# A change to a kernel

A Trainium2 kernel in raw Bass. Each change is traced through the code before it is run; then its result is given, and at the end why.

## The inputs

From the reference program:

~~~python
D_MODEL = 1024
BATCH = 1
SEQ = 512
DEPTH = 2
PLE_DIM = 256
HEAD_DIM = 64
CHUNK = 128
A_HEADS = 4
A_WIDTH = A_HEADS * HEAD_DIM
B_HEADS = 6
B_WIDTH = B_HEADS * HEAD_DIM
RET_THETA = 10000.0
C_HEADS = 6
C_KV_HEADS = 2
C_GROUP = C_HEADS // C_KV_HEADS
C_WIDTH = C_HEADS * HEAD_DIM
C_KV_WIDTH = C_KV_HEADS * HEAD_DIM
WINDOW = 128
ROPE_THETA = 500000.0
ROPE_DIM = HEAD_DIM // 4
MIX_WIDTH = A_WIDTH + B_WIDTH + C_WIDTH
IN_SIZES = (A_WIDTH, A_WIDTH, B_WIDTH, B_WIDTH, B_WIDTH, B_WIDTH, C_WIDTH, C_KV_WIDTH, C_KV_WIDTH)
IN_WIDTH = 2 * A_WIDTH + 4 * B_WIDTH + C_WIDTH + 2 * C_KV_WIDTH
D_FF = ((8 * D_MODEL + 3 * 256 - 1) // (3 * 256)) * 256
EPS = 1e-6
NEG_INF = -1e30
kernel_name = 'hymba_style_gmlp_retention_swa_hybrid'
_drawn_inputs = setup_inputs
def setup_inputs(seed: int = 0) -> dict:
    key = jax.random.key(seed)
    ks = jax.random.split(key, 19)
    f32 = jnp.float32
    def nrm(k, shape, scale):
        return jax.random.normal(k, shape, f32) * scale
    def gain(k, shape):
        return 1.0 + 0.1 * jax.random.normal(k, shape, f32)
    return {
        'x': nrm(ks[0], (BATCH, SEQ, D_MODEL), 1.0),
        'p': nrm(ks[1], (DEPTH, BATCH, SEQ, PLE_DIM), 1.0),
        'norm_mix_pre': gain(ks[2], (DEPTH, D_MODEL)),
        'w_in': nrm(ks[3], (DEPTH, D_MODEL, IN_WIDTH), D_MODEL ** -0.5),
        'gmlp_ln_w': gain(ks[4], (DEPTH, A_WIDTH)),
        'gmlp_ln_b': nrm(ks[5], (DEPTH, A_WIDTH), 0.02),
        'gmlp_ws': nrm(ks[6], (DEPTH, A_HEADS, CHUNK, CHUNK), CHUNK ** -0.5),
        'gmlp_bs': 1.0 + nrm(ks[7], (DEPTH, A_HEADS, CHUNK), 0.1),
        'ret_gn_w': gain(ks[8], (DEPTH, B_WIDTH)),
        'attn_sinks': nrm(ks[9], (DEPTH, C_HEADS), 0.5),
        'w_out': nrm(ks[10], (DEPTH, MIX_WIDTH, D_MODEL), MIX_WIDTH ** -0.5),
        'norm_mix_post': gain(ks[11], (DEPTH, D_MODEL)),
        'norm_ffn_pre': gain(ks[12], (DEPTH, D_MODEL)),
        'w_ffn_in': nrm(ks[13], (DEPTH, D_MODEL, 2 * D_FF), D_MODEL ** -0.5),
        'w_ffn_out': nrm(ks[14], (DEPTH, D_FF, D_MODEL), D_FF ** -0.5),
        'norm_ffn_post': gain(ks[15], (DEPTH, D_MODEL)),
        'w_ple_gate': nrm(ks[16], (DEPTH, D_MODEL, D_MODEL), D_MODEL ** -0.5),
        'w_ple_proj': nrm(ks[17], (DEPTH, PLE_DIM, D_MODEL), PLE_DIM ** -0.5),
        'ple_norm': gain(ks[18], (DEPTH, D_MODEL)),
    }
def setup_inputs(seed=0):
    import zlib
    import numpy as np
    out = dict(_drawn_inputs(seed))
    spreads = {}
    factors = {'gmlp_ln_b': 6.022, 'attn_sinks': 3.251}
    for name, (base, spread) in spreads.items():
        noise = np.random.default_rng([zlib.crc32(name.encode()), seed]).standard_normal(out[name].shape)
        drawn = base * np.exp(spread * noise) if base else spread * noise
        out[name] = jnp.asarray(drawn.astype(out[name].dtype))
    for name, factor in factors.items():
        out[name] = (out[name] * factor).astype(out[name].dtype)
    return out
~~~

## The kernel

This version passes the check below. Parts that the changes do not touch are left out, as marked.

~~~python
import numpy as np
import concourse.bass as bass
from concourse import mybir
F32 = mybir.dt.float32
F32R = mybir.dt.float32r
BF16 = mybir.dt.bfloat16
I32 = mybir.dt.int32
ALU = mybir.AluOpType
ACT = mybir.ActivationFunctionType
AX = mybir.AxisListType
P = 128
D = 1024
S = 512
TILES = S // P
KD = D // P
HD = 64
A_HEADS = 4
B_HEADS = 6
C_HEADS = 6
C_KV = 2
BW = B_HEADS * HD
# ... lines 22 to 31 left out
GROUPS = {
    "ckv": (2 * AW + 5 * BW, 256),
    "cq": (2 * AW + 4 * BW, BW),
    "bk": (2 * AW + BW, BW),
    "bq": (2 * AW, BW),
    "bv": (2 * AW + 2 * BW, BW),
    "a": (0, 2 * AW),
    "bg": (2 * AW + 3 * BW, BW),
}
GNAMES = list(GROUPS)
def plan_strips():
    strips = []
    for g, (_, width) in GROUPS.items():
        n = 1 if width == 256 else 2
        strips += [("in", g, i) for i in range(n)]
    strips += [("out", None, i) for i in (3, 2, 1, 0)]
    strips += [("ffn", None, j) for j in range(FCH)]
    strips += [("fo", None, i) for i in range(FCH // 2)]
    strips += [("ple", None, 0)]
    return strips
STRIPS = plan_strips()
NS = len(STRIPS)
SIDX = {s: i for i, s in enumerate(STRIPS)}
F0 = SIDX[("ffn", None, 0)]
FO0 = SIDX[("fo", None, 0)]
FAST = range(PLAIN, FCH)
NF = len(FAST)
LAST = FCH - 1
def slot_of(g):
    layer, s = divmod(g, NS)
    return (layer * (NS - NF + 1) + (s if s < FO0 else s - NF + 1)) % SLOTS
def plan_products():
    order = []
    for j in FAST:
        order += [(1, j), (5, j), (6, j)]
        order += [(7, j - 1)] if j > PLAIN else []
        order += [(3, j), (2, j)]
        order += [(4, j - 1)] if j > PLAIN else []
    return order + [(7, LAST), (4, LAST)]
PRODUCTS = plan_products()
OPERANDS = ["A11", "A12", "S1", "S3", "A22", "S2", "S4"]
LEFT = {1: "A11", 2: "A12", 3: "S4", 4: "A22", 5: "S1", 6: "S2", 7: "S3"}
RIGHT = {1: (0, 0), 2: (1, 0), 3: (1, 1)}
GATE = [1, 5, 6, 3, 7, 2, 4]
GLEFT = {1: "A11", 2: "A12", 3: "S4", 4: "A22", 5: "S1", 6: "S2", 7: "S3"}
GRIGHT = {1: "B11", 2: "B21", 3: "B22", 4: "T4", 5: "T1", 6: "T2", 7: "T3"}
USED_BY = {left: p for p, left in LEFT.items()}
COMBOS = ["S1", "S2", "S4", "S3"]
LOWS = ["A11", "S1", "S2", "S4"]
def plan_mixers():
    at = {}
    def put(u, *e):
        at.setdefault(u, []).append(e)
# ... lines 85 to 92 stand in the diff
        put(41 + c, "gmlp_v", c)
        put(42 + c, "gmlp_n", c)
    for c in range(TILES):
        put(48 + c, "ret_norm", c)
        put(50 + c, "ret_yT", c)
    return at
def plan_schedule(depth):
    ev = []
    strips = {kind: [s for s in STRIPS if s[0] == kind] for kind, _, _ in STRIPS}
    ins, o, f, fo = (strips[kind] for kind in ("in", "out", "ffn", "fo"))
    ple = ("ple", None, 0)
    layer = 0
    def add(*e, lay=None):
        ev.append((layer if lay is None else lay, e))
    def mm(strip, m, lay=None):
        add("mm", strip, m, lay=lay)
    def close(strip):
        add("conv", SIDX[strip] + SLOTS)
    def tail(pair, renew, after):
        for m in range(TILES):
            mm(pair[0], m)
            if m >= 1:
                add(*renew, m - 1)
            if m >= 2:
                add("T", after, m - 2)
                if m == TILES - 1 and after == "ffn":
                    add("hraw", 0)
                    close(pair[0])
            if m >= 1 and after == "ffn":
                add("pre", after, m - 1)
            mm(pair[1], m)
            if after == "gate" and m == 1:
                add("ghi", "T1")
                add("glo", "T1")
    for e in (("T", "mix", 0), ("conv", 0), ("mm", ins[0], 0), ("T", "mix", 1), ("pre", "mix", 0), ("T", "mix", 2),
              ("evac", ins[0], 0), ("pre", "mix", 1), ("mm", ins[0], 1), ("T", "mix", 3), ("conv", 1), ("pre", "mix", 2),
              ("evac", ins[0], 1), ("mm", ins[0], 2), ("pre", "mix", 3), ("mm", ins[0], 3), ("evac", ins[0], 2),
              ("conv", 2), ("mm", ins[1], 0), ("evac", ins[0], 3), ("mm", ins[1], 1)):
        add(*e)
    close(ins[0])
    for layer in range(depth):
        at = plan_mixers()
        u = 4
# ... lines 136 to 183 left out
        for j in FAST:
            add("step", j)
# ... lines 186 to 324 left out
for _n, _w in (("ident", P), ("rcos", 128), ("rsin", 128), ("scos", 32), ("ssin", 32), ("lowT", P),
# ... lines 326 to 329 left out
def build_trunk(nc, depth, x_in, p_t, pre_mix, w_in, ln_w, ln_b, ws_t, bs_t, gn_w, sinks, w_out,
# ... lines 331 to 370 left out
    bg = place("bg", [P, TILES, BW], F32, 80)
    bv = place("bv", [P, TILES, BW], F32, 86)
    bk = place("bk", [P, TILES, BW], F32, 92)
    bq = place("bq", [P, TILES, BW], F32, 98)
# ... lines 375 to 377 left out
    ptl = [place(f"ptl{i}", [P, C_HEADS, P], F32, (113, 64)[i]) for i in range(2)]
    ptu = [place(f"ptu{i}", [P, C_HEADS, P], F32, (116, 54)[i]) for i in range(2)]
    cq = [place(f"cq{i}", [P, BW], F32, 113 + 1.5 * i) for i in range(2)]
    ck = place("ck", [P, TILES, P], F32, 116)
    rope_x = place("rope_x", [P, BW], F32, 119)
    rope_a = place("rope_a", [P, BW], F32, 120.5)
    rope_b = place("rope_b", [P, BW], F32, 122)
    ret_oc = bq
    ret_y = bk
    ret_sq = place("ret_sq", [P, BW], F32, 120.5)
# ... lines 388 to 420 left out
    def T_(name):
        a, b = TABLE_COLS[name]
        return tab[:, a:b]
# ... lines 424 to 457 left out
    def sem(name):
        sems[name] = nc.alloc_semaphore(name)
        return sems[name]
# ... lines 461 to 463 left out
    ident_loaded = sem("ident_loaded")
    consts_loaded = sem("consts_loaded")
    params_loaded = sem("params_loaded")
    ws_loaded = sem("ws_loaded")
    post_w_loaded = sem("post_w_loaded")
    pre_w_loaded = sem("pre_w_loaded")
    mix_col_loaded = sem("mix_col_loaded")
    ple_w_loaded = sem("ple_w_loaded")
    p_loaded = sem("p_loaded")
    stored = sem("stored")
    x_first = sem("x_first")
    first_raw = [sem(f"first_raw{i}") for i in range(2)]
    first_hi = sem("first_hi")
    still_zero = sem("still_zero")
    first_lo = sem("first_lo")
    hi_ready = sem("hi_ready")
    lo_ready = sem("lo_ready")
    mm_done = sem("mm_done")
    x_T = sem("x_T")
    h_hi_ready = sem("h_hi_ready")
    h_lo_ready = sem("h_lo_ready")
    post_sq = sem("post_sq")
    post_r = sem("post_r")
    x_new = sem("x_new")
    ple_ready = sem("ple_ready")
    pre_sq = sem("pre_sq")
    pre_r = sem("pre_r")
    xn_ready = sem("xn_ready")
    evac_act = sem("evac_act")
    evac_dve = sem("evac_dve")
    ck_roped = sem("ck_roped")
    cq_roped = sem("cq_roped")
    b_roped = sem("b_roped")
    v_summed = sem("v_summed")
    v_ready = sem("v_ready")
    state_zero = sem("state_zero")
    swa_T = sem("swa_T")
    swa_cT = sem("swa_cT")
    swa_cur = sem("swa_cur")
    swa_S = sem("swa_S")
    swa_prev = sem("swa_prev")
    swa_m = sem("swa_m")
    swa_exp = sem("swa_exp")
    swa_PT = sem("swa_PT")
    swa_PTm = sem("swa_PTm")
    pt_masked0 = sem("pt_masked0")
    pt_copied1 = sem("pt_copied1")
    pt_copied0 = sem("pt_copied0")
    dv_ready = sem("dv_ready")
    swa_pn = sem("swa_pn")
    ret_T = sem("ret_T")
    ret_kqT = sem("ret_kqT")
    ret_sc = sem("ret_sc")
    ret_scm = sem("ret_scm")
    ret_o = sem("ret_o")
    ret_kv = sem("ret_kv")
    ret_state = sem("ret_state")
    ret_oread = sem("ret_oread")
    ret_v = sem("ret_v")
    ret_r = sem("ret_r")
    ret_yr = sem("ret_yr")
    y_T = sem("y_T")
    y_hi_ready = sem("y_hi_ready")
    y_lo_ready = sem("y_lo_ready")
    ws_ready = sem("ws_ready")
    gm_v = sem("gm_v")
    gm_r = sem("gm_r")
    gm_vn = sem("gm_vn")
    gm_mix = sem("gm_mix")
    gm_ya = sem("gm_ya")
    silu_ready = sem("silu_ready")
    prod_ready = sem("prod_ready")
    h_raw_ready = sem("h_raw_ready")
    t_raw = sem("t_raw")
    t_hi = sem("t_hi")
    t_lo = sem("t_lo")
    st_mm = sem("st_mm")
    st_comb = sem("st_comb")
    st_hi = sem("st_hi")
    st_lo = sem("st_lo")
    st_one = sem("st_one")
    st_two = sem("st_two")
    st_five = sem("st_five")
    st_v = sem("st_v")
    st_c12 = sem("st_c12")
    st_c22 = sem("st_c22")
    st_silu1 = sem("st_silu1")
    st_silu2 = sem("st_silu2")
    st_mid1 = sem("st_mid1")
    st_mid2 = sem("st_mid2")
    mid_hi_ready = sem("mid_hi_ready")
    mid_lo_ready = sem("mid_lo_ready")
    p_hi_ready = sem("p_hi_ready")
    p_lo_ready = sem("p_lo_ready")
# ... lines 558 to 583 left out
    for layer, e in schedule:
        if e[0] in ("swa_o", "ret_yT", "gmlp_yT"):
# ... lines 586 to 589 left out
    def t_count(layer, stage, m, half=1):
        return 2 * order_T.index((layer, stage, m)) + half + 1
    order_h = [(*t, half) for t in order_T for half in range(2) if t[1] != "gate" or t[2] < 2 or half]
    def h_count(layer, stage, m, half=1):
# ... lines 594 to 602 left out
    def g_count(layer, p, t=1):
# ... lines 604 to 651 left out
        layer, stage, m = order_post[n - 1]
# ... lines 653 to 676 left out
    def operand(layer, name, j, n=512):
# ... lines 678 to 708 left out
        layer, (kind, name, i) = g // NS, STRIPS[g % NS]
# ... lines 710 to 720 left out
        kind, name, _ = STRIPS[g % NS]
# ... lines 722 to 730 left out
        kind, name, i = STRIPS[g % NS]
# ... lines 732 to 740 left out
    def swa_bank(c, g):
        return banks[4 + 2 * (c % 2) + g]
    def ret_y_bank(c):
        return banks[7] if c < TILES - 1 else banks[5]
    with nc.Block() as block:
# ... lines 746 to 820 left out
        def _(pe):
# ... lines 822 to 963 left out
            def block_of(layer, strip, m):
# ... lines 965 to 970 left out
                elif kind == "out":
# ... lines 972 to 976 left out
                    need = {2: ("ret_yT", m), 3: ("swa_o", m), 1: ("ret_yT", m), 0: ("gmlp_yT",)}[i]
# ... lines 978 to 998 left out
            def transposes(layer, stage, m):
# ... lines 1000 to 1011 left out
                for half in range(2):
# ... lines 1013 to 1016 left out
                    for k in range(4):
                        kk = 4 * half + k
                        last = pe.transpose(t_bank(layer, stage, m, half)[:, k * P:(k + 1) * P],
                                            src[:, kk * P:(kk + 1) * P], T_("ident"))
# ... lines 1021 to 1029 left out
            for layer, e in schedule:
# ... lines 1031 to 1037 left out
                elif kind == "step":
                    j = e[1]
                    for p, i in PRODUCTS[PRODUCTS.index((1, j)):PRODUCTS.index((1, j + 1) if j < LAST else (7, LAST))]:
                        product(layer, p, i)
                elif kind == "last7":
                    product(layer, 7, LAST)
                elif kind == "last4":
                    product(layer, 4, LAST)
                elif kind == "prod":
                    gate_product(layer, e[1], e[2:] or (0, 1))
                elif kind == "swa_T":
                    c = e[1]
                    pe.wait_ge(ck_roped, layer * TILES + c + 1)
                    pe.wait_ge(cq_roped, layer * TILES + c + 1)
                    if c > 1:
                        pe.wait_ge(swa_cT, layer * TILES + c - 1)
                    for j in range(3):
                        pe.transpose(banks[6 + c % 2][:, j * P:(j + 1) * P], cq[c % 2][:, j * P:(j + 1) * P],
                                     T_("ident"))
                    pe.transpose(banks[6 + c % 2][:, 3 * P:4 * P], ck[:, c, :],
                                 T_("ident")).then_inc(swa_T, 1)
                elif kind in ("swa_cur", "swa_prev"):
                    c = e[1]
                    k0 = c if kind == "swa_cur" else c - 1
                    if k0 < 0:
                        continue
                    if kind == "swa_cur":
                        pe.wait_ge(swa_cT, layer * TILES + (TILES if c else 1))
                        if c >= 2:
                            pe.wait_ge(y_lo_ready, y_count(layer, ("swa_o", c - 2)))
                    else:
                        pe.wait_ge(swa_S, layer * TILES + c + 1)
                    for j in range(3):
                        for g in range(2):
                            last = pe.matmul(swa_bank(c, g)[:, j * P:(j + 1) * P],
                                             cT[rows(g), j, ts(c)], cT[rows(g), 3, ts(k0)],
                                             start=True, stop=True, skip_group_check=True)
                    last.then_inc(swa_cur if kind == "swa_cur" else swa_prev, 1)
                elif kind == "swa_PT":
                    c = e[1]
                    pe.wait_ge(swa_pn, layer * TILES + c + 1)
                    for hh in range(C_HEADS):
                        last = pe.transpose(swa_bank(c, hh // 3)[:, (hh % 3) * P:(hh % 3 + 1) * P],
                                            prob[c % 2][:, hh, :], T_("ident"))
                    last.then_inc(swa_PT, 1)
                elif kind == "swa_o":
                    c = e[1]
                    pe.wait_ge(swa_PTm, layer * TILES + c + 1)
                    if c:
                        pe.wait_ge(pt_copied0, layer * (TILES - 1) + c)
                        pe.wait_ge(dv_ready, layer * (TILES - 1) + c)
                    pairs = ([(ptu[c % 2], cv[:, c - 1, :, :]), (ptl[c % 2], dv[:, c % 2, :, :])] if c
                             else [(ptl[0], cv[:, 0, :, :])])
                    for i, (probs, values) in enumerate(pairs):
                        for g in range(2):
                            last = pe.matmul(swa_bank(c, 1)[rows(g), 0:BW], values[:, g, :],
                                             probs[:, 3 * g:3 * g + 3, :], start=(i == 0),
                                             stop=(i == len(pairs) - 1), skip_group_check=True)
                    last.then_inc(y_T, 1)
                elif kind == "ret_T":
                    c = e[1]
                    pe.wait_ge(b_roped, layer * 2 * TILES + TILES + c + 1)
                    if c:
                        pe.wait_ge(ret_oread, layer * TILES + c)
                        pe.wait_ge(ret_state, layer * 3 + c)
                    else:
                        pe.wait_ge(y_lo_ready, y_count(layer, ("swa_o", 2)))
                    for i, src in enumerate((bk, bq)):
                        for j in range(3):
                            last = pe.transpose(banks[4 + i][:, j * P:(j + 1) * P],
                                                src[:, c, j * P:(j + 1) * P], T_("ident"))
                    last.then_inc(ret_T, 1)
                elif kind == "ret_sc":
                    c = e[1]
                    pe.wait_ge(ret_kqT, layer * TILES + c + 1)
                    for j in range(3):
                        for g in range(2):
                            last = pe.matmul(banks[4 + g][:, j * P:(j + 1) * P], kqT[rows(g), 0, j, :],
                                             kqT[rows(g), 1, j, :], start=True, stop=True,
                                             skip_group_check=True)
                    last.then_inc(ret_sc, 1)
                elif kind == "ret_o":
                    c = e[1]
                    pe.wait_ge(ret_scm, layer * TILES + c + 1)
                    pe.wait_ge(v_ready, layer * TILES + c + 1)
                    if c:
                        pe.wait_ge(ret_state, layer * 3 + c)
                    for j in range(3):
                        if c:
                            pe.matmul(banks[4][:, j * P:(j + 1) * P], kqT[:, 1, j, :], state[:, j, :],
                                      start=True, stop=False, skip_group_check=True)
                        for g in range(2):
                            cols = slice(j * P + g * HD, j * P + (g + 1) * HD)
                            last = pe.matmul(banks[4][:, cols], scm[:, g, j, :], bv[:, c, cols],
                                             start=(c == 0), stop=True, skip_group_check=True)
                    last.then_inc(ret_o, 1)
# ... lines 1134 to 1139 left out
                elif kind == "ret_yT":
                    c = e[1]
                    pe.wait_ge(ret_yr, layer * TILES + c + 1)
                    if c == 0:
                        pe.wait_ge(y_lo_ready, y_count(layer, ("swa_o", 3)))
                    elif c < TILES - 1:
                        pe.wait_ge(y_lo_ready, y_count(layer, ("ret_yT", c - 1)))
                    for k in range(3):
                        last = pe.transpose(ret_y_bank(c)[:, k * P:(k + 1) * P], ret_y[:, c, k * P:(k + 1) * P],
                                            T_("ident"))
# ... lines 1150 to 1160 left out
                elif kind == "gmlp_yT":
                    pe.wait_ge(gm_ya, layer + 1)
                    for k in range(2):
                        for c in range(TILES):
                            last = pe.transpose(banks[6 + k][:, c * P:(c + 1) * P],
                                                uv[:, c, k * P:(k + 1) * P], T_("ident"))
                        last.then_inc(y_T, 1)
        @block.scalar
        def _(act):
# ... lines 1170 to 1174 left out
            def y_split(layer, e, bank, dst):
                n = y_count(layer, e)
                act.wait_ge(y_T, n)
                act.activation(dst, bank, ACT.Copy).then_inc(y_hi_ready, 1)
            def conv(g, both=(0, 1)):
# ... lines 1180 to 1190 left out
                for j in both:
# ... lines 1192 to 1200 left out
                    for i, (cols, col) in enumerate(in_parts(g, j)):
# ... lines 1202 to 1205 left out
                        last = act.activation(w_hi[slot_of(g)][:, j * n + cols.start:j * n + cols.stop],
                                              raw[q % RAWS][:, cols], ACT.Copy,
# ... lines 1208 to 1215 left out
            def pre(layer, stage, m):
# ... lines 1217 to 1230 left out
                act.activation(t_pre[n % 2], ss_pre[n % 2], ACT.Copy, bias=EPS).then_inc(pre_t, 1)
            def split_T(layer, stage, m, halves=(0, 1)):
                for half in halves:
# ... lines 1234 to 1236 left out
                    act.activation(dst, src, ACT.Copy).then_inc(h_hi_ready, 1)
            def copy_T(layer, m):
# ... lines 1239 to 1241 left out
                for half in range(2):
                    act.wait_ge(x_T, t_count(layer, "gate", m, half))
                    last = act.activation(raw_m[:, half, :, :],
                                          banks[2 * m + half][:, :].rearrange("p (k t) -> p k t", k=4), ACT.Copy)
                last.then_inc(h_copied, 1)
            def hi_op(layer, name):
                if name[0] == "S":
# ... lines 1249 to 1252 left out
                    last = act.activation(hi, whole, ACT.Copy)
                else:
# ... lines 1255 to 1264 left out
                    for hi, whole, _ in right(layer, name):
                        last = act.activation(hi, whole, ACT.Copy)
                last.then_inc(g_hi, 1)
            def hi_gate(layer, j):
# ... lines 1269 to 1271 left out
                act.activation(operand(layer, "A11", j, 2 * 512)[0], raw[q % RAWS][:, :],
                               ACT.Copy).then_inc(hi_ready, 1)
            def hi_up(layer, j):
# ... lines 1275 to 1277 left out
                act.activation(operand(layer, "A22", j)[0], raw[q % RAWS][:, 512:1024],
                               ACT.Copy).then_inc(hi_ready, 1)
            def hi_combo(layer, name, j):
                act.wait_ge(st_comb, 4 * (nth(layer, j) - 1) + COMBOS.index(name) + 1)
                hi, _, whole = operand(layer, name, j)
                act.activation(hi, whole, ACT.Copy).then_inc(st_hi, 1)
            for layer, e in schedule:
# ... lines 1285 to 1299 left out
                elif kind == "keep":
# ... lines 1301 to 1307 left out
                    for t in range(2):
                        act.wait_ge(g_mm, g_count(layer, p, t))
                        dst = g_bank(2, t)[:, :] if p == 1 else kept[p][:, t, :]
                        last = act.activation(dst, g_bank(p, t)[:, :], ACT.Copy)
# ... lines 1312 to 1314 left out
                elif kind == "hraw":
                    m = e[1]
                    for half in range(2):
                        act.wait_ge(h_lo_ready, h_count(layer, "ffn", m, half))
                        act.activation(h_raw[:, half, :, m * P:(m + 1) * P],
                                       banks[2 * m + half][:, :].rearrange("p (k t) -> p k t", k=4),
                                       ACT.Copy).then_inc(h_raw_ready, 1)
                elif kind == "Tc":
                    for i in range(4):
                        act.wait_ge(t_raw, 8 * layer + 5 + i)
                        act.activation(T_hi[:, i, :, :], T_sum[:, i, :, :], ACT.Copy).then_inc(t_hi, 1)
# ... lines 1326 to 1329 left out
                elif kind == "step":
# ... lines 1331 to 1341 left out
                    act.activation(one[:], st_bank(1, j)[:, 0:256], ACT.Copy).then_inc(st_one, 1)
# ... lines 1343 to 1345 left out
                    act.activation(five[j % 2][:], st_bank(5, j)[:, 0:256], ACT.Copy).then_inc(st_five, 1)
# ... lines 1347 to 1351 left out
                    act.activation(two[:], st_bank(6, j)[:, 0:256], ACT.Copy).then_inc(st_two, 1)
# ... lines 1353 to 1369 left out
                elif kind == "split":
# ... lines 1371 to 1377 left out
                    act.activation(mid_hi(k), mid[:, k, :].rearrange("p (h t) -> p h t", h=2),
                                   ACT.Copy).then_inc(mid_hi_ready, 1)
                elif kind == "post":
# ... lines 1381 to 1398 left out
                    if stage == "ffn" and m == 0:
                        act.wait_ge(p_loaded, 16 * (layer + 1))
                        act.activation(p_hi[:], p_raw[:], ACT.Copy).then_inc(p_hi_ready, 1)
                elif kind == "pre":
                    pre(layer, e[1], e[2])
                elif kind == "aside":
                    act.wait_ge(ple_ready, (layer + 1) * TILES)
                    act.wait_ge(g_mm, g_count(layer, 7))
                    act.activation(banks[7][:, 256:512], g_bank(4, 1)[:, 256:512], ACT.Copy).then_inc(g_aside, 1)
# ... lines 1408 to 1418 left out
                        act.wait_ge(g_half, layer + 1)
                    for t in e[2:] or (0, 1):
                        src = kept[5][:, t, :] if p == 7 else g_bank(p, t)[:, :]
                        parts = halves_of(layer, p, t)
                        for i, cols in enumerate(parts):
                            if len(parts) == 2 and i == 0:
                                act.wait_ge(g_first, 1)
                            elif p in (2, 4):
                                act.wait_ge(g_mm, g_count(layer, p, t))
                            if i:
                                src = banks[7][:, :]
                            act.activation(sig[p][:, t, cols], src[:, cols], ACT.Sigmoid).then_inc(g_sig, 1)
                elif kind == "mid":
                    j = e[1]
                    act.wait_ge(mm_done, mm_count(layer, ("ffn", None, j), 1))
                    if j or layer:
                        act.wait_ge(prod_ready, layer * PLAIN + j)
                    if j == 0:
                        act.wait_ge(gm_vn, (layer + 1) * TILES)
                    act.activation(silu_g[:], banks[2 * (j % 4)][:, :], ACT.Silu).then_inc(silu_ready, 1)
                elif kind == "swa_T":
                    c = e[1]
                    act.wait_ge(swa_T, layer * TILES + c + 1)
                    act.activation(cT[:, :, c * P:(c + 1) * P],
                                   banks[6 + c % 2][:, :].rearrange("p (k t) -> p k t", k=4),
                                   ACT.Copy).then_inc(swa_cT, 1)
                elif kind == "swa_cur":
                    c = e[1]
                    act.wait_ge(swa_cur, layer * TILES + c + 1)
                    if c >= 2:
                        act.wait_ge(swa_PT, layer * TILES + c - 1)
                    for g in range(2):
                        last = act.activation(prob[c % 2][:, 3 * g:3 * g + 3, :],
                                              swa_bank(c, g)[:, 0:BW].rearrange("p (h t) -> p h t", h=3),
                                              ACT.Copy)
                    last.then_inc(swa_S, 1)
                elif kind == "swa_prev":
                    c = e[1]
                    act.wait_ge(swa_m, layer * TILES + c + 1)
                    for hh in range(C_HEADS):
                        act.activation(prob[c % 2][:, hh, :], prob[c % 2][:, hh, :], ACT.Exp, scale=HD ** -0.5,
                                       bias=negm[c % 2][:, hh:hh + 1], accum_out=psum_k[c % 2][:, hh:hh + 1])
                    act.activation(esink[c % 2], dsink[c % 2], ACT.Exp).then_inc(swa_exp, 1)
                elif kind == "swa_PT" and e[1]:
                    c = e[1]
# ... lines 1464 to 1475 stand in the diff
                    act.wait_ge(ret_T, layer * TILES + c + 1)
                    for i in range(2):
                        last = act.activation(kqT[:, i, :, :],
                                              banks[4 + i][:, 0:BW].rearrange("p (k t) -> p k t", k=3),
                                              ACT.Copy)
                    last.then_inc(ret_kqT, 1)
                elif kind == "ret_o":
                    c = e[1]
                    act.wait_ge(ret_o, layer * TILES + c + 1)
                    act.activation(ret_oc[:, c, :], banks[4][:, 0:BW], ACT.Copy)
                    if c or layer:
                        act.wait_ge(ret_v, layer * TILES + c)
                    act.activation(ret_sq[:], banks[4][:, 0:BW], ACT.Square).then_inc(ret_oread, 1)
                elif kind == "ret_yT":
                    c = e[1]
                    y_split(layer, e, ret_y_bank(c)[:, 0:BW].rearrange("p (k t) -> p k t", k=3),
                            y_hi[:, 2:5, c * P:(c + 1) * P])
                elif kind == "gmlp_yT":
                    n = y_count(layer, e)
                    for k in range(2):
                        act.wait_ge(y_T, n - 1 + k)
                        act.activation(y_hi[:, k, :], banks[6 + k][:, :], ACT.Copy).then_inc(y_hi_ready, 1)
                elif kind in ("mm", "evac") and e[1][0] == "in":
                    _, strip, m = e
                    name = strip[1]
                    if (kind == "evac") != (layer == 0 and name == "ckv"):
                        continue
                    if strip != group_final(name) or name not in ACT_EVAC:
                        continue
                    act.wait_ge(mm_done, mm_count(layer, strip, m))
                    if name == "ckv":
                        act.wait_ge(pre_r, pre_count(layer, "mix", m))
                        act.activation(ck[:, m, :], banks[m][:, 0:P], ACT.Copy, scale=r_mix[m])
                        act.activation(cv[:, m, :, 0:HD], banks[m][:, P:2 * P].rearrange("p (g d) -> p g d", g=2),
                                       ACT.Copy, scale=r_mix[m]).then_inc(evac_act, 1)
                    elif name == "cq":
                        if m >= 2:
                            act.wait_ge(swa_T, layer * TILES + m - 1)
                        act.activation(cq[m % 2][:].rearrange("p (j g d) -> p g j d", j=3, g=2),
                                       banks[m][:, 0:BW].rearrange("p (g j d) -> p g j d", j=3, g=2),
                                       ACT.Copy, scale=r_mix[m]).then_inc(evac_act, 1)
                    elif name == "bv":
                        act.activation(bv[:, m, :], banks[m][:, 0:BW], ACT.Copy).then_inc(evac_act, 1)
                    elif name == "bg":
                        act.activation(bg[:, m, :], banks[m][:, 0:BW], ACT.Silu, scale=r_mix[m]).then_inc(evac_act, 1)
                    else:
                        if m == 0:
                            act.wait_ge(swa_prev, (layer + 1) * 3)
# ... lines 1524 to 1526 left out
        def _(pool):
            steps = [0]
            def step(ins):
# ... lines 1530 to 1535 left out
            def pre(layer, stage, m):
# ... lines 1537 to 1545 left out
                if stage == "mix":
# ... lines 1547 to 1550 left out
                    pool.tensor_scalar(s_v[m], T_("ks")[:, h], r_mix[m], r_mix[m], ALU.mult, ALU.mult)
                    step(pool.tensor_scalar(s_o[m], T_("qs")[:, h], r_mix[m], None, ALU.mult))
            for layer, e in schedule:
# ... lines 1554 to 1566 left out
                elif kind == "swa_cur" and e[1] == 0:
# ... lines 1568 to 1574 left out
                elif kind == "mm" and e[1] == group_final("bv"):
# ... lines 1576 to 1578 left out
                    step(pool.tensor_scalar(v_shift[m], v_sum[m], -1.0 / HD, None, ALU.mult))
                    pool.wait_ge(evac_act, evac(layer, "bv", m)[1])
                    step(pool.tensor_tensor(v, v, v_shift[m][:, :, None].to_broadcast([P, 6, HD]), ALU.add))
                    pool.tensor_tensor(v, v, s_v[m][:, :, None].to_broadcast([P, 6, HD]), ALU.mult).then_inc(v_ready, 1)
                elif kind == "ret_o":
# ... lines 1584 to 1589 left out
                    step(pool.tensor_tensor(rvt, rvar[c], s_o[c], ALU.mult))
                    step(pool.tensor_tensor(rvt, rvt, s_o[c], ALU.mult))
                    step(pool.tensor_scalar(rvt, rvt, 1.0 / HD, EPS, ALU.mult, ALU.add))
                    step(pool.tensor_tensor(rr, rvt, half_neg, ALU.pow))
                    step(pool.tensor_tensor(rr, rr, s_o[c], ALU.mult))
                    pool.tensor_tensor(oc, oc, rr[:, :, None].to_broadcast([P, 6, HD]), ALU.mult).then_inc(ret_r, 1)
                elif kind == "swa_cur":
                    c = e[1]
                    pool.wait_ge(evac_act, evac(layer, "ckv", c)[1])
                    if c > 2:
                        pool.wait_ge(y_T, y_count(layer, ("swa_o", c - 2)))
                    pool.tensor_tensor(dv[:, c % 2, :, :], cv[:, c, :, :], cv[:, c - 1, :, :],
                                       ALU.subtract).then_inc(dv_ready, 1)
                elif kind == "gmlp_v":
# ... lines 1604 to 1609 left out
                    step(pool.tensor_scalar(gvt, gvar, 1.0 / HD, EPS, ALU.mult, ALU.add))
                    pool.tensor_tensor(gr[e[1] % 2], gvt, half_neg[:, 0:A_HEADS], ALU.pow).then_inc(gm_r, 1)
                elif kind == "gmlp_n":
# ... lines 1613 to 1618 left out
                    step(pool.tensor_tensor(vch, vch, gr[m % 2][:, :, None].to_broadcast([P, A_HEADS, HD]), ALU.mult))
                    step(pool.tensor_tensor(vn[:, m, :], vn[:, m, :], lnw[:], ALU.mult))
                    pool.tensor_tensor(vn[:, m, :], vn[:, m, :], lnb[:], ALU.add).then_inc(gm_vn, 1)
        @block.vector
        def _(dve):
            counts = {}
            def done(ins, signal):
                counts[signal.name] = counts.get(signal.name, 0) + 1
                ins.then_inc(signal, 1)
                return signal, counts[signal.name]
# ... lines 1629 to 1631 left out
            def step(ins):
# ... lines 1633 to 1635 left out
            def conv(g, both=(0, 1)):
# ... lines 1637 to 1639 left out
                for j in both:
# ... lines 1641 to 1645 left out
                    for i, (cols, col) in enumerate(in_parts(g, j)):
# ... lines 1647 to 1654 left out
                        else:
                            last = dve.scalar_tensor_tensor(out=lo[:, cols], in0=raw[q % RAWS][:, cols],
                                                            scalar=col, in1=hi[:, cols],
                                                            op0=ALU.mult, op1=ALU.subtract)
                    done(last, lo_ready)
            def pre(layer, m):
# ... lines 1661 to 1666 left out
                for c in (slice(0, 512), slice(512, D)):
                    done(dve.scalar_tensor_tensor(out=xn[(xn_count(layer, m) - 1) % 2][:, c], in0=x[:, m, c],
                                                  scalar=r_pre[n % 2], in1=pre_w[:, c],
                                                  op0=ALU.mult, op1=ALU.mult), xn_ready)
            def rope_full(layer, which, m):
                dst = (bk, bq)[which]
                xr = banks[m][:, 0:BW].rearrange("p (h s d) -> p h s d", h=6, s=2)
                ar = rope_a[:].rearrange("p (h s d) -> p h s d", h=6, s=2)
                br = rope_b[:].rearrange("p (h s d) -> p h s d", h=6, s=2)
                cos = T_("rcos")[:, m * 32:(m + 1) * 32][:, None, None, :].to_broadcast([P, 6, 2, 32])
                sin = T_("rsin")[:, m * 32:(m + 1) * 32][:, None, None, :].to_broadcast([P, 6, 2, 32])
                landed(spent.get("rope"))
                dve.tensor_tensor(ar, xr, cos, ALU.mult)
                landed(done(dve.tensor_tensor(br, xr, sin, ALU.mult), evac_dve))
# ... lines 1681 to 1683 left out
            def rope_part(buf, n, m, signal):
# ... lines 1685 to 1688 left out
                cos = T_("scos")[:, m * 8:(m + 1) * 8][:, None, None, :].to_broadcast([P, n, 2, 8])
                sin = T_("ssin")[:, m * 8:(m + 1) * 8][:, None, None, :].to_broadcast([P, n, 2, 8])
                dve.tensor_tensor(ar, xr, cos, ALU.mult)
                step(dve.tensor_tensor(br, xr, sin, ALU.mult))
                dve.tensor_tensor(xr[:, :, 0, :], ar[:, :, 0, :], br[:, :, 1, :], ALU.subtract)
                spent["rope"] = done(dve.tensor_tensor(xr[:, :, 1, :], ar[:, :, 1, :], br[:, :, 0, :], ALU.add), signal)
            def y_split(layer, e, bank, hi, lo):
                dve.wait_ge(y_hi_ready, y_count(layer, e))
                done(dve.tensor_tensor(lo, bank, hi.bitcast(F32), ALU.subtract), y_lo_ready)
            def mask3(ap):
                return ap[:, None, :].to_broadcast([P, 3, P])
# ... lines 1700 to 1794 left out
            def mid1(layer, j):
                dve.wait_ge(st_mm, st_count(layer, 4, j))
                dve.wait_ge(st_silu1, nth(layer, j))
                done(dve.tensor_tensor(mid[:, j, 0:256], silu_g[:, j % 2 * 256:j % 2 * 256 + 256],
                                       st_bank(4, j)[:, 0:256], ALU.mult), st_mid1)
# ... lines 1800 to 1804 left out
            def mid2(layer, j):
                dve.wait_ge(st_silu2, nth(layer, j))
                landed(combos["C22"])
                done(dve.tensor_tensor(mid[:, j, 256:512], silu_u[:], five[j % 2][:], ALU.mult), st_mid2)
            for layer, e in schedule:
# ... lines 1810 to 1859 left out
                elif kind == "step":
# ... lines 1861 to 1908 left out
                elif kind == "post":
# ... lines 1910 to 1922 left out
                    for half in range(2):
                        c = slice(half * 512, half * 512 + 512)
                        dst = ple_n[:, m, c] if stage == "ple" else upd[:, c]
                        last = dve.scalar_tensor_tensor(out=dst, in0=banks[2 * m + half][:, :],
                                                        scalar=r_post[n % 2], in1=wrow[:, c],
                                                        op0=ALU.mult, op1=ALU.mult)
                    if stage == "ple":
                        done(last, ple_ready)
                    else:
# ... lines 1932 to 1935 left out
                        else:
                            step(last)
# ... lines 1938 to 1945 left out
                elif kind == "gated" and e[1] in (3, 7):
# ... lines 1947 to 1950 left out
                    step(dve.tensor_tensor(sig[p][:], sig[p][:], ple_n[:, m0:m0 + 2, part], ALU.mult))
                    both = x[:, m0:m0 + 2, part]
                    done(dve.tensor_tensor(both, both, sig[p][:], ALU.add), g_half if p == 3 else g_late)
                elif kind == "gated":
                    p = e[1]
                    n = 8 * layer + 2 * (3, 7, 2, 4).index(p)
                    m0, block = g_block(p)
                    for t in e[2:] or (0, 1):
                        m = m0 + t
                        for i, cols in enumerate(halves_of(layer, p, t)):
                            dve.wait_ge(g_sig, n + t + i + 1)
                            s = sig[p][:, t, cols]
                            part = slice(block.start + cols.start, block.start + cols.stop)
                            step(dve.tensor_tensor(s, s, ple_n[:, m, part], ALU.mult))
                            done(dve.tensor_tensor(x[:, m, part], x[:, m, part], s, ALU.add),
                                 last_x if ends(layer, m) else x_new)
                elif kind == "mid":
                    j = e[1]
                    dve.wait_ge(silu_ready, layer * PLAIN + j + 1)
                    done(dve.tensor_tensor(mid[:, j, :], silu_g[:], banks[2 * (j % 4) + 1][:, :],
                                           ALU.mult), prod_ready)
                elif kind == "swa_prev":
                    c = e[1]
                    dve.wait_ge(swa_S, layer * TILES + c + 1)
                    if c == 0:
                        dve.wait_ge(params_loaded, 16 * 5 * (layer + 1))
                        dve.wait_ge(consts_loaded, 16)
                        landed(spent.get("nsnk"))
                        spent["nsnk"] = done(dve.tensor_scalar(nsnk, snk, -1.0, None, ALU.mult), dve_step)
                    else:
                        dve.wait_ge(swa_prev, layer * 3 + c)
                    o = c % 2
                    for g in range(2):
                        old = (swa_bank(c, g)[:, 0:BW].rearrange("p (h t) -> p h t", h=3) if c
                               else neg_big[:, :, None].to_broadcast([P, 3, P]))
                        last = dve.copy_predicated(prob[o][:, 3 * g:3 * g + 3, :], mask3(later_m[:]), old)
                    step(last)
                    step(dve.tensor_reduce(mx[o], prob[o][:], AX.X, ALU.max))
                    step(dve.scalar_tensor_tensor(out=negm[o], in0=mx[o], scalar=-(HD ** -0.5), in1=nsnk,
                                                  op0=ALU.mult, op1=ALU.min))
                    done(dve.tensor_tensor(dsink[o], snk, negm[o], ALU.add), swa_m)
                elif kind == "swa_norm":
                    c = e[1]
                    o = c % 2
                    dve.wait_ge(swa_exp, layer * TILES + c + 1)
                    step(dve.tensor_tensor(rl[o], psum_k[o], esink[o], ALU.add))
# ... lines 1997 to 2003 stand in the diff
                        if g and c:
                            dve.wait_ge(pt_copied1, layer * (TILES - 1) + c)
# ... lines 2006 to 2014 stand in the diff
                    dve.wait_ge(ret_sc, layer * TILES + c + 1)
                    for g in range(2):
                        last = dve.tensor_tensor(scm[:, g, :, :],
                                                 banks[4 + g][:, 0:BW].rearrange("p (h t) -> p h t", h=3),
                                                 mask3(T_("lowT")), ALU.mult)
                    done(last, ret_scm)
                elif kind == "ret_o":
                    c = e[1]
                    if c < TILES - 1:
                        dve.wait_ge(ret_kv, layer * 3 + c + 1)
                        if c == 0:
                            dve.wait_ge(state_zero, layer + 1)
                        landed(spent.get("state"))
                        for r in (slice(0, HD), slice(HD, P)):
                            st = state[r, :, r]
                            kv = banks[5][:, 0:BW].rearrange("p (j e) -> p j e", j=3)[r, :, r]
                            last = dve.tensor_tensor(st, st, kv, ALU.add)
                        spent["state"] = done(last, ret_state)
                    dve.wait_ge(ret_oread, layer * TILES + c + 1)
                    done(dve.tensor_reduce(rvar[c], heads(ret_sq[:], 6), AX.X, ALU.add), ret_v)
                elif kind == "ret_norm":
                    c = e[1]
                    dve.wait_ge(evac_act, evac(layer, "bg", c)[1])
                    dve.wait_ge(ret_r, layer * TILES + c + 1)
                    done(dve.tensor_tensor(ret_y[:, c, :], ret_oc[:, c, :], bg[:, c, :], ALU.mult), ret_yr)
                elif kind == "ret_yT":
                    c = e[1]
                    y_split(layer, e, ret_y_bank(c)[:, 0:BW].rearrange("p (k t) -> p k t", k=3),
                            y_hi[:, 2:5, c * P:(c + 1) * P], y_lo[:, 2:5, c * P:(c + 1) * P])
                elif kind == "gmlp_v":
                    m = e[1]
                    dve.wait_ge(evac_act, evac(layer, "a", m)[1])
                    v = heads(uv[:, m, AW:2 * AW], A_HEADS)
                    step(dve.tensor_reduce(gmu, v, AX.X, ALU.add))
                    step(dve.tensor_scalar(gmu, gmu, 1.0 / HD, None, ALU.mult))
                    step(dve.tensor_tensor(heads(vn[:, m, :], A_HEADS), v,
                                           gmu[:, :, None].to_broadcast([P, A_HEADS, HD]), ALU.subtract))
                    step(dve.tensor_tensor(vsq[:], vn[:, m, :], vn[:, m, :], ALU.mult))
                    if m or layer:
                        dve.wait_ge(gm_r, layer * TILES + m)
                    done(dve.tensor_reduce(gvar, heads(vsq[:], A_HEADS), AX.X, ALU.add), gm_v)
                elif kind == "gmlp_mix":
                    dve.wait_ge(gm_mix, layer + 1)
# ... lines 2058 to 2064 left out
                    done(dve.tensor_tensor(u, u, vn[:], ALU.mult), gm_ya)
# ... lines 2066 to 2091 left out
def heads_in_pairs(w):
    low = AW + BW
# ... lines 2094 to 2127 left out
~~~

## The check

Each version is built for the chip and then run in the instruction-level simulator with its race detector on. The run must end, and the outputs must be finite and agree with the reference within bounds. A version can fail by a data race, a semaphore race, a deadlock, NaN or inf, wrong values, a read of memory that it has not written, or a refusal by the build. The simulator fills memory that was never written with NaN and refuses most reads of bytes that still belong to an earlier tile.

## Change 1, to the kernel above

~~~diff
--- before.py
+++ after.py
@@ -85,8 +85,23 @@
     for c in range(TILES):
         put(10 + c, "swa_T", c)
         u = (13, 18, 23, 28)[c]
-        for step, name in zip((0, 1, (2, 1, 2, 2)[c], 5, 7), ("swa_cur", "swa_prev", "swa_norm", "swa_PT", "swa_o")):
-            put(u + step, name, c)
+        put(u, "swa_cur", c)
+        if c > 1:
+            put(u, "swa_copy", c - 1)
+        if c:
+            put(u + (1 if c < 3 else 2), "swa_yhi", c - 1)
+        put(u + 1, "swa_prev", c)
+        if c:
+            put(u + (1 if c < 2 else 2), "swa_ylo", c - 1)
+        put(u + (2, 1, 2, 2)[c], "swa_norm", c)
+        put(u + 5, "swa_PT", c)
+        put(u + 5, "swa_mask", c)
+        if c == TILES - 1:
+            put(u + 5, "swa_copy", c)
+        put(u + 7, "swa_o", c)
+        if c == TILES - 1:
+            put(u + 7, "swa_yhi", c)
+            put(u + 7, "swa_ylo", c)
         u = (33, 37, 41, 45)[c]
         for step, name in zip((0, 2, 3), ("ret_T", "ret_sc", "ret_o")):
             put(u + step, name, c)
@@ -1464,12 +1479,14 @@
                     act.wait_ge(swa_PT, layer * TILES + c + 1)
                     act.activation(ptu[c % 2][:, 3:6, :], swa_bank(c, 1)[:, 0:BW].rearrange("p (h t) -> p h t", h=3),
                                    ACT.Copy).then_inc(pt_copied1, 1)
+                elif kind == "swa_copy":
+                    c = e[1]
                     act.wait_ge(pt_masked0, layer * TILES + c + 1)
                     act.activation(ptu[c % 2][:, 0:3, :], swa_bank(c, 0)[:, 0:BW].rearrange("p (h t) -> p h t", h=3),
                                    ACT.Copy).then_inc(pt_copied0, 1)
-                elif kind == "swa_o":
-                    c = e[1]
-                    y_split(layer, e, swa_bank(c, 1)[:, 0:BW].rearrange("p (k t) -> p k t", k=3),
+                elif kind == "swa_yhi":
+                    c = e[1]
+                    y_split(layer, ("swa_o", c), swa_bank(c, 1)[:, 0:BW].rearrange("p (k t) -> p k t", k=3),
                             y_hi[:, 5:8, c * P:(c + 1) * P])
                 elif kind == "ret_T":
                     c = e[1]
@@ -1997,7 +2014,7 @@
                     step(dve.reciprocal(rl[o], rl[o]))
                     done(dve.tensor_tensor(prob[o][:], prob[o][:], rl[o][:, :, None].to_broadcast([P, 6, P]),
                                            ALU.mult), swa_pn)
-                elif kind == "swa_PT":
+                elif kind == "swa_mask":
                     c = e[1]
                     dve.wait_ge(swa_PT, layer * TILES + c + 1)
                     for g in range(2):
@@ -2006,9 +2023,9 @@
                         b3 = swa_bank(c, g)[:, 0:BW].rearrange("p (h t) -> p h t", h=3)
                         done(dve.tensor_tensor(ptl[c % 2][:, 3 * g:3 * g + 3, :], b3, mask3(T_("lowT")), ALU.mult),
                              (pt_masked0, swa_PTm)[g])
-                elif kind == "swa_o":
-                    c = e[1]
-                    y_split(layer, e, swa_bank(c, 1)[:, 0:BW].rearrange("p (k t) -> p k t", k=3),
+                elif kind == "swa_ylo":
+                    c = e[1]
+                    y_split(layer, ("swa_o", c), swa_bank(c, 1)[:, 0:BW].rearrange("p (k t) -> p k t", k=3),
                             y_hi[:, 5:8, c * P:(c + 1) * P], y_lo[:, 5:8, c * P:(c + 1) * P])
                 elif kind == "ret_sc":
                     c = e[1]
~~~

### Trace

1. Hunks in order.
 - H1, `plan_mixers`: the zip of five events is replaced. New events are `swa_copy`, `swa_yhi`, `swa_ylo` and `swa_mask`. `swa_T`, `swa_cur`, `swa_prev`, `swa_norm`, `swa_PT` and `swa_o` keep their units.
 - H2, ACT: the copy of bank `swa_bank(c,0)` into `ptu[c % 2][:, 0:3]` (waits `pt_masked0`, increments `pt_copied0`) moves to `swa_copy`. The y_hi split moves to `swa_yhi` with key `("swa_o", c)`.
 - H3, DVE: the mask into `ptl` runs on `swa_mask`.
 - H4, DVE: the y_lo split runs on `swa_ylo`.

2. The unit lists are worked out by hand. `put` appends, and the loop runs c = 0..3.
 - 13: cur0. 14: prev0. 15: norm0.
 - 18: PT0, mask0, cur1.
 - 19: yhi0, prev1, ylo0, norm1. 20: o0.
 - 23: PT1, mask1, cur2, copy1.
 - 24: yhi1, prev2. 25: o1, ylo1, norm2.
 - 28: PT2, mask2, cur3, copy2. 29: prev3.
 - 30: o2, yhi2, ylo2, norm3.
 - 33: ret_T0 (put in the c = 0 pass), PT3, mask3, copy3.
 - 35: ret_sc0, o3, yhi3, ylo3.
 Each of copy1..3, yhi0..3, ylo0..3 and mask0..3 appears once. There is no copy0, matching the old `e[1]` condition.

3. Do the semaphore counts still agree? `pt_masked0` is raised by mask c = 0..3 and waited at `layer * TILES + c + 1`; copy1 in layer 0 waits 2, from mask0 and mask1. `pt_copied0` is raised by copy1..3; o1 waits `layer * (TILES - 1) + c` = 1 and o3 waits 3. `swa_PTm` for o0 is 1. The y order is collected from `"swa_o", "ret_yT", "gmlp_yT"`, still present under those names, and both splits pass `("swa_o", c)`, so `y_count` finds the key. ACT issues yhi0,1,2,3 before any `ret_yT` (unit 50 on), DVE likewise. Every count matches.

4. yhi0 stands in unit 19 but o0, which raises `y_T`, stands in unit 20. Does this forward wait close a cycle? ACT stops at `act.wait_ge(y_T, n)` before exp1 (prev1). DVE runs prev1, then stops in ylo0 on `y_hi_ready`. PE must reach o0 without any later ACT or DVE work.
 - prev1 on PE waits `swa_S` = 2, raised by ACT cur1 in unit 18, ahead of yhi0.
 - o0 waits `swa_PTm` = 1, raised by mask0 in unit 18. With c = 0, mask0 has no `pt_copied1` wait, and it needs only `swa_PT` = 1. PT0 needs `swa_pn` = 1 from norm0 in unit 15.
 - DVE prev1 waits `swa_prev` = 1 from PE prev1, which stands before o0.

5. The projection matmuls between are the remaining risk. The prologue issues `conv` 0, 1, 2 and then `close(ins[0])`, i.e. `conv(SLOTS)`, which points to three slots. Event placement (swa_T at 10+c, ret_o at 36, gmlp_v at 41) fits one matmul per unit: cq in 4–11, bk in 12–19, bq in 20–27. Unit 19 is then bk's second strip, m = 3, and unit 20 is bq's first, m = 0. Its strip has index 5 and is converted on the close of index 2, near unit 11. It needs bank 0 free of bk m = 0, roped by DVE about unit 16. Both stand before the stall. The placement loop itself (136 to 183) is left out, so this is an inference. No cycle appears in the printed lines.

6. The second forward wait is yhi1 in 24 against o1 in 25. o1 needs `swa_PTm` = 2 (mask1, 23), `pt_copied0` = 1 (copy1, 23, ahead of yhi1 on ACT) and `dv_ready` = 1 (Pool, cur1). PE prev2 needs `swa_S` = 3 from ACT cur2 in 23. Strip index 6 was converted on the close of index 3, near unit 15. DVE is not stalled until ylo1 in 25. No later ACT event feeds PE here. For c = 2 and 3, o precedes yhi in the list.

7. In unit 23, ACT now runs copied1, cur2, copy1. Could cur2 hold up copy1 in a ring? ACT cur2 waits `swa_cur` = 3. PE cur2 waits `y_lo_ready` for o0, which is ylo0 in unit 19, and follows PT1 on PE. ACT also waits `swa_PT` = 1, long met. mask1's second half waits `pt_copied1` = 1, raised ahead of cur2 on ACT. mask1 never waits copy1. The same shape holds in unit 28: cur3 needs ylo1 from unit 25. It drains.

8. PSUM banks. The Trainium skill's page on PSUM says two engines on one bank and quadrant at once collide, reads against reads included. c = 1 uses banks 6 and 7, c = 2 uses 4 and 5. ACT copied1 reads 7 while DVE's first half reads 6; DVE's second half goes to 7 only after `pt_copied1`; copy1 reads 6 only after `pt_masked0`. cur2 on ACT reads 4 and 5 while DVE is on 6 and 7. PE cur2 writes 4 and 5 after `y_lo_ready` of o0; ylo0 waits `y_hi_ready`, so both readers of bank 5 are finished. Bank 4's mask0 read precedes ylo0 through `swa_PTm` and o0.

9. Delayed reads: is a bank reused before yhi or ylo? Bank 7 (c = 1) is rewritten by cur3, guarded by `y_count(layer, ("swa_o", c - 2))`. Bank 5 (c = 2) is rewritten by ret_T0, which waits for o2's `y_lo_ready`; ylo2 stands in 30, before 33. Bank 4 (copy2): o2 waited `pt_copied0`, and ret_T0 follows. Bank 7 (c = 3): ret_yT0 waits for `("swa_o", 3)`. Those guards cover the moved reads.

10. SBUF. `ptu[0][:, 0:3]` written by copy2 in 28: its last reader is swa_T (the `ck` overlap), since o0 reads only `ptl[0]`. PE issues PT2 after both, and the Trainium skill's TensorE page says matmuls complete in program order; the earlier `swa_PT` wait on ACT covers it. For `ptu[1]` at copy3, o1 precedes PT3 likewise. cur2 writes `prob[0]` after `swa_PT` = 1, and copy1 does not touch `prob`. y_hi columns 5:8 for chunk c are still written only after o c on PE, so the earlier unit number does not make the write earlier than PE's o.

11. exp1 now follows yhi0 on ACT, and norm1 follows ylo0 on DVE. Norm1 waits `swa_exp` = 2, and exp1 waits `swa_m` = 2 from DVE prev1, which precedes ylo0. Had ylo0 stood before DVE prev1, PE would still reach o0. PT1 is in unit 23, so only time is spent. Operands, shapes and engines are those of the old instructions. Layer 1 repeats this with offsets of `TILES` and `TILES - 1`.

12. Weighing: no fault is found. The riskiest access is yhi0's wait on an o0 listed later; it is closed by `pe.wait_ge(swa_PTm, layer * TILES + c + 1)` being fed from unit 18 and by `swa_S` from cur1. What remains open is the unseen placement of convs and matmuls, where a deadlock would be the likely form. The forecast is a pass.

Verdict before the run: it passes the check (chance of passing: 88 in 100).

### Result

The version passed the check. It also gave the right result on a Trainium2 chip.

## Why change 1 passed

A near version failed with a data race:

~~~text
PsumBankConflict: PSUM bank conflict (core 0): DVE READ(bank6) and the earlier Activation READ(bank6) both use PSUM bank 6, partitions 0-31, and nothing orders them: the earlier instruction is Activation instruction #92 and engine DVE is only synchronized with Activation instructions through #90.
Prior Instruction I-9778 : ACT Activation out=[dt.float32@ptu1_105_set:[[768, 128], [1, 384]]] in=[dt.float32@bank6_set:[[512, 128], [1, 384]], 0, 1, 0] func=ActivationFunctionType.Copy  update:S[pt_copied]++1
[cut]
~~~

From that version to this one (the hunks that bear on the fault; one other is left out):

~~~diff
--- before.py
+++ after.py
@@ -86,6 +86,21 @@
         put(10 + c, "swa_T", c)
         u = (13, 18, 23, 28)[c]
-        for step, name in zip((0, 1, (2, 1, 2, 2)[c], 5, 7), ("swa_cur", "swa_prev", "swa_norm", "swa_PT", "swa_o")):
-            put(u + step, name, c)
+        put(u, "swa_cur", c)
+        if c > 1:
+            put(u, "swa_copy", c - 1)
+        if c:
+            put(u + (1 if c < 3 else 2), "swa_yhi", c - 1)
+        put(u + 1, "swa_prev", c)
+        if c:
+            put(u + (1 if c < 2 else 2), "swa_ylo", c - 1)
+        put(u + (2, 1, 2, 2)[c], "swa_norm", c)
+        put(u + 5, "swa_PT", c)
+        put(u + 5, "swa_mask", c)
+        if c == TILES - 1:
+            put(u + 5, "swa_copy", c)
+        put(u + 7, "swa_o", c)
+        if c == TILES - 1:
+            put(u + 7, "swa_yhi", c)
+            put(u + 7, "swa_ylo", c)
         u = (33, 37, 41, 45)[c]
         for step, name in zip((0, 2, 3), ("ret_T", "ret_sc", "ret_o")):
@@ -507,5 +522,7 @@
     swa_PT = sem("swa_PT")
     swa_PTm = sem("swa_PTm")
-    pt_copied = sem("pt_copied")
+    pt_masked0 = sem("pt_masked0")
+    pt_copied1 = sem("pt_copied1")
+    pt_copied0 = sem("pt_copied0")
     dv_ready = sem("dv_ready")
     swa_pn = sem("swa_pn")
@@ -1461,11 +1478,14 @@
                     c = e[1]
                     act.wait_ge(swa_PT, layer * TILES + c + 1)
-                    for g in (1, 0):
-                        last = act.activation(ptu[c % 2][:, 3 * g:3 * g + 3, :],
-                                              swa_bank(c, g)[:, 0:BW].rearrange("p (h t) -> p h t", h=3), ACT.Copy)
-                    last.then_inc(pt_copied, 1)
-                elif kind == "swa_o":
-                    c = e[1]
-                    y_split(layer, e, swa_bank(c, 1)[:, 0:BW].rearrange("p (k t) -> p k t", k=3),
+                    act.activation(ptu[c % 2][:, 3:6, :], swa_bank(c, 1)[:, 0:BW].rearrange("p (h t) -> p h t", h=3),
+                                   ACT.Copy).then_inc(pt_copied1, 1)
+                elif kind == "swa_copy":
+                    c = e[1]
+                    act.wait_ge(pt_masked0, layer * TILES + c + 1)
+                    act.activation(ptu[c % 2][:, 0:3, :], swa_bank(c, 0)[:, 0:BW].rearrange("p (h t) -> p h t", h=3),
+                                   ACT.Copy).then_inc(pt_copied0, 1)
+                elif kind == "swa_yhi":
+                    c = e[1]
+                    y_split(layer, ("swa_o", c), swa_bank(c, 1)[:, 0:BW].rearrange("p (k t) -> p k t", k=3),
                             y_hi[:, 5:8, c * P:(c + 1) * P])
                 elif kind == "ret_T":
@@ -1995,14 +2015,16 @@
                     done(dve.tensor_tensor(prob[o][:], prob[o][:], rl[o][:, :, None].to_broadcast([P, 6, P]),
                                            ALU.mult), swa_pn)
-                elif kind == "swa_PT":
+                elif kind == "swa_mask":
                     c = e[1]
                     dve.wait_ge(swa_PT, layer * TILES + c + 1)
                     for g in range(2):
+                        if g and c:
+                            dve.wait_ge(pt_copied1, layer * (TILES - 1) + c)
                         b3 = swa_bank(c, g)[:, 0:BW].rearrange("p (h t) -> p h t", h=3)
-                        last = dve.tensor_tensor(ptl[c % 2][:, 3 * g:3 * g + 3, :], b3, mask3(T_("lowT")), ALU.mult)
-                    done(last, swa_PTm)
-                elif kind == "swa_o":
-                    c = e[1]
-                    y_split(layer, e, swa_bank(c, 1)[:, 0:BW].rearrange("p (k t) -> p k t", k=3),
+                        done(dve.tensor_tensor(ptl[c % 2][:, 3 * g:3 * g + 3, :], b3, mask3(T_("lowT")), ALU.mult),
+                             (pt_masked0, swa_PTm)[g])
+                elif kind == "swa_ylo":
+                    c = e[1]
+                    y_split(layer, ("swa_o", c), swa_bank(c, 1)[:, 0:BW].rearrange("p (k t) -> p k t", k=3),
                             y_hi[:, 5:8, c * P:(c + 1) * P], y_lo[:, 5:8, c * P:(c + 1) * P])
                 elif kind == "ret_sc":
~~~

The place most easily broken is the pair of readers of one `swa_bank`. ACT copies it into `ptu`, and DVE masks it into `ptl`. Change 1 moves the g = 0 copy into `swa_copy` and the mask into `swa_mask`, but the waits travel with them. `act.wait_ge(pt_masked0, layer * TILES + c + 1)` keeps ACT off bank 6 until DVE's first half is done. `dve.wait_ge(pt_copied1, layer * (TILES - 1) + c)` keeps DVE off bank 7 until ACT has left it.

The near version had neither wait. ACT ran `for g in (1, 0)` and DVE g = 0 then 1, staggered only by position. Its message names an ACT Copy of bank 6 into `ptu1` and a DVE read of bank 6: c odd, g = 0, and the DVE side is likely the mask. The rule is in the message, and the skill page on PSUM agrees: two engines on one bank and quadrant collide, reads included.

The new order also holds. `swa_yhi` 0 and 1 wait on ACT for a `swa_o` listed a unit later. PE reaches it because mask 0 and 1, `swa_cur` 1 and 2 and copy 1 are issued earlier. The late reads of `swa_bank(c, 1)` are guarded by `y_lo_ready` waits in `swa_cur`, `ret_T` and `ret_yT`.

The trace in hindsight. The forecast was right. Step 8 decided it on the banks, naming both `pt_masked0` and `pt_copied1`; steps 4, 6 and 7 decided it on deadlock. Recounted: `swa_bank(1, g)` gives 6 and 7, `swa_bank(2, g)` gives 4 and 5; yhi0 is in unit 19 against o0 in 20, yhi1 in 24 against o1 in 25, yhi2 in 30 after o2. Step 5, and step 6's remark on strip index 6, rested on the left-out placement loop and an inferred three slots. The simulator pass settles the deadlock doubt left in step 12 for that run. The chip gave the right result in its own run.

To carry over. When a change moves one of two engines' reads of a PSUM bank to another place in the schedule, check that a semaphore wait still orders the later read after the earlier one, since reads against reads conflict too. Where a wait now precedes its producer in the event list, check that the producer's engine needs nothing issued after that wait.
